# A change to a kernel

A Trainium2 kernel in Tile. Each change is traced through the code before it is run; then its result is given, and at the end why.

## The inputs

From the reference program:

~~~python
D_MODEL = 1024
BATCH = 1
SEQ = 256
DEPTH = 2
GRID_W = 64
CTX_LEN = 256
Q_BLOCK = 128
ROPE_THETA = 10000.0
NORM_EPS = 1e-6
N_MOD = 6
GQA_HEADS = 8
GQA_KV_HEADS = 2
GQA_GROUP = GQA_HEADS // GQA_KV_HEADS
GQA_HEAD_DIM = 64
GQA_WIDTH = GQA_HEADS * GQA_HEAD_DIM
LRU_WIDTH = 512
LRU_BLOCKS = 8
LRU_BLOCK_W = LRU_WIDTH // LRU_BLOCKS
CONV_WIDTH = 4
CONV_PAD = (1, 2)
LRU_C = 8.0
MLA_HEADS = 8
MLA_NOPE = 64
MLA_ROPE = 32
MLA_V = 64
MLA_Q_LORA = 384
MLA_KV_LORA = 256
MLA_WIDTH = MLA_HEADS * MLA_V
N_BRANCHES = 3
IN_WIDTHS = (GQA_WIDTH, GQA_KV_HEADS * GQA_HEAD_DIM, GQA_KV_HEADS * GQA_HEAD_DIM, LRU_WIDTH, LRU_WIDTH,
             MLA_Q_LORA, MLA_KV_LORA, MLA_ROPE, N_BRANCHES * D_MODEL)
IN_WIDTH = sum(IN_WIDTHS)
N_EXPERTS = 16
N_GROUPS = 4
EXPERTS_PER_GROUP = N_EXPERTS // N_GROUPS
TOPK_GROUPS = 1
GROUP_SCORE_TOPK = 2
TOP_K = 2
EXPERT_FF = 512
ROUTED_SCALE = 1.0
kernel_name = 'hybrid_gqa_rglru_mla_moe_prefix'
~~~

The reference program's inputs, by name, type and shape:

~~~text
x: float32 [1, 256, 1024]
c: float32 [1, 1024]
ctx: float32 [1, 256, 1024]
c_ctx: float32 [1024]
w_mod: float32 [2, 1024, 6144]
b_mod: float32 [2, 6144]
norm_mix: float32 [2, 1024]
norm_ffn: float32 [2, 1024]
w_in: float32 [2, 1024, 5536]
gqa_q_norm: float32 [2, 64]
gqa_k_norm: float32 [2, 64]
conv_w: float32 [2, 4, 512]
conv_b: float32 [2, 512]
lru_w_a: float32 [2, 2, 8, 64, 64]
lru_b_a: float32 [2, 2, 512]
lru_w_i: float32 [2, 2, 8, 64, 64]
lru_b_i: float32 [2, 2, 512]
lru_lam: float32 [2, 2, 512]
mla_q_a_norm: float32 [2, 384]
mla_w_qb: float32 [2, 384, 768]
mla_kv_a_norm: float32 [2, 256]
mla_w_kvb: float32 [2, 256, 1024]
w_branch_attn: float32 [2, 512, 1024]
w_branch_lru: float32 [2, 512, 1024]
w_branch_mla: float32 [2, 512, 1024]
w_out: float32 [2, 1024, 1024]
router_w: float32 [1024, 16]
router_bias: float32 [16]
moe_w_gate: float32 [2, 16, 1024, 512]
moe_w_up: float32 [2, 16, 1024, 512]
moe_w_down: float32 [2, 16, 512, 1024]
final_norm: float32 [1024]
~~~

## The kernel

This version passes the check below. Parts that the changes do not touch are left out, as marked.

~~~python
# ... lines 1 to 4 stand in the diff
import concourse.bass as bass
import concourse.tile as tile
from concourse import mybir
from concourse.bass import ds
F32 = mybir.dt.float32
F32R = mybir.dt.float32r
BF = mybir.dt.bfloat16
I32 = mybir.dt.int32
AF = mybir.ActivationFunctionType
OP = mybir.AluOpType
# ... lines 15 to 17 left out
D = 1024
KC = D // 128
NL = 2
EPS = 1e-6
NE = 16
# ... lines 23 to 25 left out
WG = 2048
SPLIT = 512
NS = 2
ND = NE - NS
# ... lines 30 to 32 left out
MADE = ((0,), (1,), (2,), (3,), (4,), (5, 6), (7, 8), (9, 10), (12, 13), (0, 11), (15,), (14,))
HALF = {p: (b, i) for b in range(5, 10) for i, p in enumerate(MADE[b])}
KEPT = (4, 8)
ROWS = {b: 128 * i for i, b in enumerate((0, 9, 1, 2, 3, 5, 6, 7, 10, 11))}
NROW = 128 * len(ROWS)
PROW = [ROWS.get(p, 0) if p < 5 else ROWS.get(HALF[p][0], 0) + 64 * HALF[p][1] for p in range(ND)]
PCAP = [0 if (p if p < 5 else HALF[p][0]) in KEPT else n for p, n in enumerate(DCAP)]
LISTED = (11, 10, 5, 1), (6, 2, 9, 0), (7, 3, 4, 8)
N0 = (5, 4)
NW = (4, 6, 6)
# ... lines 43 to 57 left out
class Net:
    def __init__(self, tc, ins, out, ctx):
        self.tc, self.nc, self.I, self.out, self.ctx = tc, tc.nc, ins, out, ctx
        e = ctx.enter_context
        self.const = e(tc.tile_pool(name="const", bufs=1))
        self.small = e(tc.tile_pool(name="small", bufs=4))
        self.wp = e(tc.tile_pool(name="wp", bufs=4))
        self.ps = e(tc.tile_pool(name="ps", bufs=1, space=PSUM))
# ... lines 66 to 72 stand in the diff
    def c(self, name):
        o, w = _OFF[name]
        return self.cp[:, o:o + w]
    def acc(self):
        return self.ps.tile([128, 512], F32, name="acc", bufs=4)
    def at(self):
        return self.ps.tile([128, 512], F32, name="at", bufs=2)
    def tp(self):
        return self.ps.tile([128, 512], F32, name="tp", bufs=2)
    def load(self, src, k):
# ... lines 83 to 85 left out
        w = self.wp.tile([128, WG], F32, name="w")
# ... lines 87 to 91 left out
    def copy(self, out, in_):
        self.flip ^= 1
        if self.flip:
            self.nc.scalar.copy(out, in_)
        else:
            self.nc.vector.tensor_copy(out, in_)
# ... lines 98 to 100 left out
    def fill(self):
        self.credit += self.rate
        while self.credit >= 1:
            self.credit -= 1
            next(self.units, None)
    def drain(self):
        for _ in self.units:
            pass
    @contextmanager
    def in_order(self, engine):
        bb = self.nc.cur_bb.bb
        n = len(bb.instructions)
        yield
        ins = [i for i in bb.instructions[n:] if i.engine == engine]
        for a, b in zip(ins, ins[1:]):
            self.tc.add_manual_dep(b, a.name, mybir.DependencyInfo(mybir.DependencyClass.NoSync,
                                                                   mybir.DependencyReason.DATA), reason="in_order")
    def mm3(self, acc, ah, al, bh, bl, start, stop):
        nc = self.nc
        nc.tensor.matmul(acc, ah, bh, start=start, stop=False)
        nc.tensor.matmul(acc, ah, bl, start=False, stop=False)
        nc.tensor.matmul(acc, al, bh, start=False, stop=stop)
    def rstd(self, ss, n, width, out=None):
        nc = self.nc
        v = self.small.tile([128, 8], F32, name="rv")
        r = self.small.tile([128, 8], F32, name="rr") if out is None else out
# ... lines 127 to 129 left out
    def split(self, src):
# ... lines 131 to 134 left out
        nc.scalar.copy(h, src)
        nc.vector.tensor_sub(l, src, h.bitcast(F32))
        return h, l
    def proj_pairs(self, parts, lh, ll, evac):
        n = parts[0][0].shape[2]
        kc = sum(h.shape[1] for h, _ in parts)
        for pair in ((2, 3), (0, 1)):
            accs = {t: self.acc() for t in pair}
            kk = 0
            for h, l in parts:
                for k in range(h.shape[1]):
                    for t in pair:
# ... lines 147 to 151 left out
            for t in pair:
# ... lines 153 to 158 left out
    def proj_tok(self, ws, lh, ll, tiles, evac, first=0, pre=()):
        accs = {t: self.acc() for t in tiles}
        n = ws[0].shape[2]
        kc = sum(w.shape[1] for w in ws)
# ... lines 163 to 165 left out
        for w in ws:
            for k0 in range(0, w.shape[1], step):
                h, l = pre.pop(0) if pre else self.split(w[:, k0:min(k0 + step, w.shape[1])])
                for k in range(h.shape[1]):
                    for t in tiles:
                        a = slice((t - first) * 128, (t - first + 1) * 128)
# ... lines 172 to 176 left out
    def proj_ch(self, w, hh, hl, t0, bank=None):
        nc = self.nc
        a = (bank or self.acc)()
# ... lines 180 to 189 left out
    def setup(self):
# ... lines 191 to 208 left out
        self.xd = self.dr.tile([512, D], F32, name="xd")
        self.h2d = self.dr.tile([512, D], F32, name="h2d")
        self.yd = self.dr.tile([NROW + 1, D], F32, name="yd")
        self.hp4, self.hn4, self.hba, self.hbi = (const.tile([128, 16], F32, name=n)
                                                  for n in ("hp4", "hn4", "hba", "hbi"))
        with self.pool("setup", side="right") as T:
# ... lines 215 to 221 left out
            nc.scalar.activation(x, z, AF.Exp, scale=-1.0)
# ... lines 223 to 237 left out
    def mod_steps(self, l, g):
# ... lines 239 to 241 left out
        ps = self.at() if (l, g) == (0, 1) else self.acc()
# ... lines 243 to 261 left out
        if g:
            X = self.const.tile([128, 2, 8], F32, name=f"mod{l}{g}")
# ... lines 264 to 291 left out
    def first_in(self, hp, hh, hl):
        nc = self.nc
        xT = hp.tile([128, 8, 512], F32, name="xT")
# ... lines 295 to 304 left out
        def turn(t):
            x = xs[t]
            self.norm_x(x, x, hp.tile([128, D], F32, name="junk"))
            for k0 in (0, 4):
                tp = self.tp()
                for k in range(4):
                    nc.tensor.transpose(tp[:, k * 128:(k + 1) * 128], x[:, (k0 + k) * 128:(k0 + k + 1) * 128],
                                        self.ident)
                self.copy(xT[:, k0:k0 + 4, t * 128:(t + 1) * 128], tp.rearrange("p (k q) -> p k q", q=128))
# ... lines 314 to 336 left out
        def parts(n, w, k, m):
# ... lines 338 to 450 left out
    def gqa_in(self, l, G, T, hh, hl, tiles, pre):
# ... lines 452 to 460 left out
        gs = G.tile([128, 64], F32, name="gs")
# ... lines 462 to 516 left out
        if l:
            qs = []
            self.proj_tok(pre[0], hh, hl, tiles, lambda *a: qs.append(a), pre=pre[1])
            pairs = self.proj_pairs(self.split_kv(l), hh, hl, put_kv)
# ... lines 521 to 627 left out
    def mla_in(self, l, M, T, hh, hl, tiles):
# ... lines 629 to 650 left out
        def flip(src, n, nt, g, dh, dl):
# ... lines 652 to 666 left out
    def mla_half(self, l, half, T, tiles, om):
# ... lines 668 to 686 left out
        def flip(src, dst, tl):
# ... lines 688 to 715 left out
    def branch(self, l, b, o, T, th, m, mh=None, ml=None, ws=None):
# ... lines 717 to 741 left out
    def after_mix(self, l, XP, tiles, mh, ml, x, h2, ws, oh=None):
        nc = self.nc
        nt = len(tiles)
        rt = self.routing_tiles(XP, l, nt)
        rw = self.c("rw").rearrange("p (k e) -> p k e", e=NE)
        with self.pool("am", side="left" if l else "right") as T:
            G = {}
            xT = {1: T.tile([128, 8, 256], F32, name="xT")} if l else {}
            def rows(s):
# ... lines 751 to 762 left out
                full = [128, 8, NE]
# ... lines 764 to 771 left out
            ssq = {}
            def proj(s, n):
                cols = slice(n * 512, (n + 1) * 512)
                def put(t, a):
# ... lines 776 to 778 left out
                    if n == 0:
                        ssq[t] = self.small.tile([128, 2], F32, name="ssq")
                    nc.scalar.activation(y, x[t][:, cols], AF.Square, accum_out=ssq[t][:, n:n + 1])
                self.proj_tok(ws[n], mh, ml, (2 * s, 2 * s + 1), put, tiles[0])
            def flip(s, n):
                if s not in xT:
                    xT[s] = T.tile([128, 8, 256], F32, name="xT")
# ... lines 786 to 862 left out
    def routing_tiles(self, pool, l, nt):
# ... lines 864 to 868 left out
        if l == 0:
            r["idx"] = pool.tile([128, 12], I32, name="ridx")
            r["idx1"] = pool.tile([128, 1], I32, name="ridx1")
            r["tok"] = pool.tile([128, len(KEPT), 4], F32, name="rtok")
            r["ws"] = pool.tile([128, len(KEPT)], F32, name="rws")
# ... lines 874 to 879 left out
            r["slot"] = pool.tile([128, NE // 2], I32, name="rslot")
        return r
    def choose(self, T, rt, lg, i0):
# ... lines 883 to 888 left out
        nc.scalar.activation(th, lg, AF.Tanh, scale=0.5)
# ... lines 890 to 923 left out
        pr, w1, w2, tot = tl("pr", NE), tl("w1", 1), tl("w2", 1), tl("tot", 1)
        V.tensor_mul(pr, o1, sc)
        V.tensor_reduce(w1, pr, axis=AX.X, op=OP.add)
        V.tensor_mul(pr, o2, sc)
        V.tensor_reduce(w2, pr, axis=AX.X, op=OP.add)
        V.tensor_add(tot, w1, w2)
        V.reciprocal(tot, tot)
        V.tensor_mul(rt["w1"][:, t2], w1, tot)
        V.tensor_mul(rt["w2"][:, t2], w2, tot)
        if "idx" not in rt:
            V.tensor_mul(rt["we"], o1, rt["w1"].to_broadcast([128, 2, NE]))
            V.tensor_mul(pr, o2, rt["w2"].to_broadcast([128, 2, NE]))
# ... lines 936 to 952 left out
    def parts(self, T, w, out):
# ... lines 954 to 960 left out
    def found(self, T, ps, idx, tok=None, ws=None):
# ... lines 962 to 978 left out
        fg, on, po1, wv = (big[:, o + i * nb:o + (i + 1) * nb] for i in range(4))
# ... lines 980 to 986 left out
        V.tensor_tensor_scan(po1, on, fl1, 0.0, op0=OP.mult, op1=OP.add)
# ... lines 988 to 1009 left out
    def slot_tokens(self, T, out, src, idx):
        V = self.nc.vector
        f4 = None
        for i, s in enumerate(src):
# ... lines 1014 to 1023 left out
        V.tensor_copy(idx, f)
# ... lines 1025 to 1029 left out
    def slots(self, T, P, rt):
# ... lines 1031 to 1034 left out
        def listed(P, bs, ranks):
            ps = self.at()
            outs = [ps[:, 10 * i:10 * i + (5 * len(MADE[b]) if b in KEPT else 2)] for i, b in enumerate(bs)]
            for b, o in zip(bs, outs):
                self.tokens(marked(P, ranks(b)), o, tw[b] if b in KEPT else self.toki)
            for b, o in zip(bs, outs):
                i = KEPT.index(b) if b in KEPT else None
                self.found(P, o, rt["idx"][:, b:b + 1],
                           *(() if i is None else (rt["tok"][:, i], rt["ws"][:, i:i + 1])))
# ... lines 1044 to 1061 left out
        full = [128, ND, ND]
        V.scalar_tensor_tensor(ky, cn, float(NE), self.c("adj"), op0=OP.mult, op1=OP.add)
        kd = ky[:, NS:]
        V.tensor_tensor(cm, kd[:, None, :].to_broadcast(full), kd[:, :, None].to_broadcast(full), op=OP.is_gt)
        V.tensor_reduce(rk, cm, axis=AX.X, op=OP.add)
        V.tensor_tensor(pm, rk[:, :, None].to_broadcast(full), self.c("iota")[:, None, :ND].to_broadcast(full),
                        op=OP.is_equal)
        pt = pm.rearrange("p e q -> p q e")
        V.tensor_tensor(cm, pt, self.c("iota")[:, None, NS:].to_broadcast(full), op=OP.mult)
# ... lines 1071 to 1082 left out
        V.tensor_mul(we, rt["oh1"], rt["w1"].to_broadcast([128, nt, NE]))
        V.tensor_mul(pr, rt["oh2"], rt["w2"].to_broadcast([128, nt, NE]))
        V.tensor_add(we, we, pr)
        o, tw = 0, {}
        for b in KEPT:
            lp = MADE[b]
# ... lines 1089 to 1096 left out
        self.parts(P, pr[:, :, :o], wt[..., 2:])
        tw = {b: wt[:, :, i:i + n] for b, (i, n) in tw.items()}
        def ranks(b):
            p = MADE[b][0]
            return r2 if b == 9 else rt["rm"][:, :, p - ND:p - ND + 1] if b > 9 else rp[:, :, p:p + len(MADE[b])]
# ... lines 1102 to 1104 left out
        T = P
        cap = T.tile([128, NE], F32, name="xcap")
        V.memset(cap[:, :NS], 128.0)
        V.tensor_mul(cm, pm, self.c("dcap")[:, None, :].to_broadcast(full))
        V.tensor_reduce(cap[:, NS:], cm, axis=AX.X, op=OP.add)
        self.extras(0, rt, cn, cap, T.tile([128, XR], F32, name="xp2"))
        base, most = (T.tile([128, NE], F32, name=n) for n in ("xrb", "xrc"))
        for e in range(NS):
            V.memset(base[:, e:e + 1], float(ROWS[11 - e]))
        V.memset(most[:, :NS], 128.0)
        for dst, name in ((base, "prow"), (most, "pcap")):
            V.tensor_mul(cm, pm, self.c(name)[:, None, :].to_broadcast(full))
# ... lines 1117 to 1124 left out
        for i, o in enumerate((rt["oh1"], rt["oh2"])):
# ... lines 1126 to 1130 left out
    def wtile(self):
        p = self.wq[self.wi % len(self.wq)]
        self.wi += 1
        return p.tile([128, WG], F32, name="w")
    def wload(self, src, k):
        w = self.wtile()
        self.nc.sync.dma_start(w, src)
        return w.rearrange("p (k n) -> p k n", k=k)
    def gather(self, T, idx, n, name="xg", bufs=None, src=None):
        xg = T.tile([128, D], F32, name=name, bufs=bufs)
        self.nc.gpsimd.indirect_dma_start(out=xg[:n], out_offset=None, in_=self.h2d if src is None else src,
                                          in_offset=bass.IndirectOffsetOnAxis(ap=idx, axis=0))
        return xg
    def onehot(self, T, cols, name, wt=None):
# ... lines 1145 to 1148 left out
        for t in range(nt):
            for i, (c, s) in enumerate(cols):
                n = s.stop - s.start
                if wt is None:
# ... lines 1153 to 1166 left out
    def pick_early(self, h2, oh):
        nc = self.nc
        tps = [self.tp(), self.tp()]
        for t in range(4):
            for i, tp in enumerate(tps):
# ... lines 1172 to 1178 left out
    def full_x(self, T):
# ... lines 1180 to 1182 left out
        def put(k0, t3):
            nc.scalar.copy(xh[:, k0:k0 + 4], t3)
            nc.vector.tensor_sub(xl[:, k0:k0 + 4], t3, xh[:, k0:k0 + 4].bitcast(F32))
        return xh, xl, put
    def full_gather(self, T, T2, idx, *name):
        return self.full_turned(T, self.gather(T2, idx, 128, *name))
    def full_turned(self, T, xg):
        nc = self.nc
        xh, xl, put = self.full_x(T)
        for k0 in (0, 4):
            tp = self.tp()
            for k in range(4):
# ... lines 1195 to 1214 stand in the diff
        tp = self.tp()
        for k in range(4):
            nc.tensor.transpose(tp[:, k * 128:(k + 1) * 128], act[:, k * 128:(k + 1) * 128], self.ident)
# ... lines 1218 to 1232 stand in the diff
            for k in range(4):
# ... lines 1234 to 1251 stand in the diff
        nc = self.nc
        tp = self.tp()
        for k in range(4):
            nc.tensor.transpose(tp[:, k * 64:(k + 1) * 64], act[64:, k * 128:(k + 1) * 128], self.ident[64:, 64:])
        return nc.vector.tensor_copy(aT[:, :, 64 * j:64 * j + 64], tp[:, :256].rearrange("p (k q) -> p k q", q=64))
    def outputs(self, aT, wd, acc, turns=False):
        ya = []
        for k, n in [(k, n) for n in range(2) for k in range(4)] if turns else [(k, n) for k in range(4) for n in range(2)]:
            if k == 0:
                ya.append(acc())
            for j, w in enumerate(wd):
                self.nc.tensor.matmul(ya[n][64 * j:64 * j + 64], aT[:, k, 64 * j:64 * j + 64],
                                      w[k // 2][:, k % 2, n * 512:(n + 1) * 512],
                                      start=k == 0, stop=k == 3, tile_position=(0, 64 * j))
        return ya
    def places(self, T, cols, wt):
# ... lines 1268 to 1274 left out
        nc.scalar.copy(ot, tp[:, :n * 128].rearrange("p (t q) -> p t q", t=n))
# ... lines 1276 to 1280 left out
        for i, (_, s) in enumerate(cols):
            nc.vector.tensor_copy(w[s], a[s, i:i + 1])
        return ot, w
    def weighted(self, yh, yl, ya, w):
        nc = self.nc
        for n in range(2):
            nc.scalar.activation(yh[:, n], ya[n], AF.Copy, scale=w)
            nc.vector.scalar_tensor_tensor(yl[:, n], ya[n], w, yh[:, n].bitcast(F32), op0=OP.mult, op1=OP.subtract)
    def gated(self, T, y, ya, w, gate):
# ... lines 1290 to 1296 stand in the diff
    def spread(self, ot, tok):
        self.nc.vector.tensor_tensor(ot, self.c("place")[:, None].to_broadcast([128, 4, 128]),
                                     tok[:, :, None].to_broadcast([128, 4, 128]), op=OP.is_equal)
        return ot
    def scatter(self, ys, put, bank):
        for t in (2, 3, 0, 1):
            for n in range(2):
                a = bank()
                for i, (yh, yl, ot) in enumerate(ys):
                    self.nc.tensor.matmul(a, ot[:, t], yh[:, n], start=i == 0, stop=False)
                    self.nc.tensor.matmul(a, ot[:, t], yl[:, n], start=False, stop=i == len(ys) - 1)
                put(t, n, a)
                yield
    NAMES = ("moeg", "moeu", "moed")
    def expert_loads(self, l, wq):
        self.wi, self.wq, self.loaded = 0, wq, collections.deque()
        gu, dn = self.NAMES[:2], self.NAMES[2:]
        if l:
            order = [(m, e) for e in range(0, NE + 2, 2) for m, e in (*((m, e) for m in gu), *((m, e + i - 2) for i in range(2) for m in dn),
                                                                     *((m, e + 1) for m in gu)) if 0 <= e < NE]
        else:
            order = [(m, e) for e in range(NS) for m in self.NAMES]
        return (self.wload(self.I[m][l, e, h], 2 if m in dn else 4) for m, e in order for h in range(2))
    def early(self, n):
        for _ in range(n):
            self.loaded.append(next(self.granules))
    def loads(self, n):
        return [self.loaded.popleft() if self.loaded else next(self.granules) for _ in range(n)]
    def expert_at(self, l, e, names=NAMES):
        return [[self.wload(self.I[m][l][ds(e, 1), h].rearrange("a p n -> p (a n)"), 2 if m == "moed" else 4)
                 for h in range(2)] for m in names]
    def moe0(self, rt, x, h2, hs, wa):
        nc = self.nc
        eng = [mybir.EngineType.SP]
        with ExitStack() as st:
            e = st.enter_context
            w2, T = e(self.pool("w2", N0[1])), e(self.pool("moe", 2))
            self.wq += [w2] * N0[1]
# ... lines 1335 to 1346 stand in the diff
                c = x[t][:, n * 512:(n + 1) * 512]
                nc.vector.tensor_add(c, c, a)
# ... lines 1349 to 1375 stand in the diff
                place(k0, t3)
            next(slots)
            for t in (2, 3):
                nc.gpsimd.dma_start(self.h2d[t * 128:(t + 1) * 128], h2[t])
            xg = self.gather(T, rt["idx1"], 128, "yh", 1)
            zero = T.tile([128, D], F32, name="yl", bufs=1)
            nc.vector.memset(zero[0:1], 0.0)
            nc.gpsimd.dma_start(self.yd[NROW:NROW + 1], zero[0:1])
# ... lines 1384 to 1454 stand in the diff
                for i in range(2):
# ... lines 1456 to 1470 stand in the diff
            X = e(self.pool("ex"))
            ctl = rt["ctl"]
            cnt = self.counter(T2)
            self.wi, self.wq = 0, [w2] * N0[1] + [wa] * 5
            n = nc.values_load(ctl[0:1, 0:1], min_val=0, max_val=XB[0])
            with self.tc.For_i(0, n, 1) as i:
                ex = nc.values_load(ctl[0:1, ds(i + 1, 1)], engines=eng, min_val=0, max_val=NE - 1)
                wx = self.expert_at(0, ex)
# ... lines 1479 to 1481 left out
                tw = X.tile([128, 4, 5], BF, name="xtw")
                ix, ws, tok = X.tile([128, 1], I32, name="ix"), X.tile([128, 1], F32, name="xw"), X.tile([128, 4], F32, name="xt")
                nc.vector.tensor_tensor(oh, self.c("place")[:, None].to_broadcast(fs), rc.to_broadcast(fs), op=OP.is_equal)
                nc.vector.tensor_copy(tw[..., :2], self.toki)
                self.parts(X, wc.rearrange("p t o -> p (t o)"), tw[..., 2:])
                ps = self.at()[:, :5]
                self.tokens(oh, ps, tw)
# ... lines 1489 to 1498 stand in the diff
    def counter(self, T):
        cnt = T.tile([128, 1], F32, name="cnt", bufs=1)
        self.nc.vector.memset(cnt, 0.0)
        return cnt
    def extra(self, T, rt, cnt, *weights):
        V = self.nc.vector
        ls = rt["ls"]
# ... lines 1506 to 1517 left out
        for i, src in enumerate((rt["rm"],) + weights):
            out.append(T.tile([128, nt, 1], F32, name=f"ex{i}", bufs=1))
# ... lines 1520 to 1522 left out
        return out
    def moe1(self, rt, x):
        nc = self.nc
        V = nc.vector
        self.spx.close()
        At, Bt = self.modAB[1, 2], self.modAB[1, 1]
        with ExitStack() as st:
# ... lines 1530 to 1536 stand in the diff
                for i in range(4):
                    k = k0 + i
                    a, b = At[:, 1, k:k + 1], Bt[:, 1, k:k + 1]
                    if i % 2:
                        nc.scalar.activation(xT[:, k], t3[:, i], AF.Identity, scale=a, bias=b)
                    else:
                        V.tensor_scalar(xT[:, k], t3[:, i], a, b, op0=OP.mult, op1=OP.add)
            def inputs(cols):
                xT = T.tile([128, 8, 128], F32, name="xT")
                r = rt["r"].rearrange("p (t o) -> p t o", o=1)
                for k0, t3 in self.pick(x, self.onehot(T, cols, "oh", [r] * len(cols)), self.tp):
                    put(xT, k0, t3)
                return xT
            def fetch(xg, idx):
                nc.gpsimd.indirect_dma_start(out=xg, out_offset=None, in_=self.h2d,
                                             in_offset=bass.IndirectOffsetOnAxis(ap=idx, axis=0))
            def fetched(xT, xg):
                for k0 in (0, 4):
                    tp = self.tp()
                    for k in range(4):
                        nc.tensor.transpose(tp[:, k * 128:(k + 1) * 128], xg[:, (k0 + k) * 128:(k0 + k + 1) * 128],
                                            self.ident)
                    put(xT, k0, tp.rearrange("p (k q) -> p k q", q=128))
                    yield
            def gated(ya, w, m):
                yh, yl = (T.tile([128, 2, 512], F32R, name=f"y{p}", bufs=1) for p in "hl")
                for n in range(2):
                    c = slice(n * 512, (n + 1) * 512)
                    yo = T.tile([128, 512], F32, name="act", bufs=3)
                    V.scalar_tensor_tensor(yo[:m], ya[n][:m], w[:m], g2[:m, c], op0=OP.mult, op1=OP.mult)
                    nc.scalar.copy(yh[:m, n], yo[:m])
                    V.tensor_sub(yl[:m, n], yo[:m], yh[:m, n].bitcast(F32))
                return yh, yl
            def add(y, ot, m, last):
                for t in range(2):
                    for n in range(2):
                        r = res[t][n] if m == 128 else self.at()
                        for i, v in enumerate(y):
                            nc.tensor.matmul(r, ot[:m, t], v[:m, n], start=m < 128 and i == 0, stop=last and i == 1)
# ... lines 1576 to 1582 left out
            fn, order = x[1], ExitStack()
            def gain():
                for n in range(2):
# ... lines 1586 to 1590 left out
                    nc.scalar.copy(fn[:, n * 512:(n + 1) * 512], a)
                    yield
            def out(p, aT, rate, *first):
                ot, w = self.places(T, columns(p), rt["we"][:, :, 2 * p:2 * p + 2])
                dn = self.loads(4)
                y = gated(self.outputs(aT, (dn[:2], dn[2:]), self.at, True), w, 128)
                self.feed(rate, *first, add(y, ot, 128, p == NE // 2 - 1))
            nxt = inputs(columns(0))
            xn = [T.tile([128, D], F32, name=f"y{p}", bufs=1) for p in "hl"]
            nc.scalar.activation(xn[0], x[0], AF.Copy, scale=rt["r"][:, 0:1])
# ... lines 1601 to 1605 left out
            for p in range(NE // 2):
                if 0 < p < NE // 2 - 1:
                    fetch(x[(p + 1) % 2], rt["slot"][:, p + 1:p + 2])
                xT = nxt
                g = self.loads(4)
                if p == 0:
                    act = self.half_in(T, xT[:, :, :64], (g[:2], g[2:]), self.at)
                else:
                    prev, a1 = aT, act
                    act = self.half_in(T, xT[:, :, :64], (g[:2], g[2:]), self.at, lambda: self.turned(prev, a1, 1))
                if p + 1 < NE // 2:
                    nxt = T.tile([128, 8, 128], F32, name="xT")
                if p:
                    out(p - 1, aT, 0.13, fetched(nxt, x[(p + 1) % 2]) if p + 1 < NE // 2 else gain())
                g = self.loads(4)
                if p == 0:
                    res = [[self.acc(), self.acc()] for _ in x]
                    for t, xt in enumerate(x):
                        for n in range(2):
                            nc.tensor.matmul(res[t][n], self.ident, xt[:, n * 512:(n + 1) * 512], start=True, stop=False)
                    fetch(x[1], rt["slot"][:, 1:2])
                aT, a0 = T.tile([128, 4, 128], F32, name="aT", bufs=1), act
                act = self.half_in(T, xT[:, :, 64:], (g[:2], g[2:]), self.at, lambda: self.turned(aT, a0, 0))
                self.drain()
                if p == 0:
                    for _ in fetched(nxt, x[1]):
                        pass
                    self.slots1(T, rt, T.tile([128, D], F32, name="yl", bufs=1))
                    order.enter_context(self.in_order(mybir.EngineType.PE))
            self.turned(aT, act, 1)
            out(p, aT, 0)
            self.drain()
            order.close()
# ... lines 1639 to 1641 left out
            with self.tc.For_i(0, n, 1) as i:
                ex = nc.values_load(ctl[0:1, ds(i + 1, 1)], engines=[mybir.EngineType.SP], min_val=0, max_val=NE - 1)
                ws = self.expert_at(1, ex)
                rc, wc = self.extra(T, rt, cnt, rt["we"])
                cols = [(rc, slice(0, 128))]
                aT = T.tile([128, 4, 128], F32, name="aT", bufs=1)
                self.slot_tokens(T, self.tp(), [rc], rt["slot"][:, :1])
                fetch(x[0], rt["slot"][:, :1])
                xT = T.tile([128, 8, 128], F32, name="xT")
                for _ in fetched(xT, x[0]):
                    pass
                self.turned(aT, self.half_in(T, xT[:, :, :64], ws, self.at), 0)
                ot, w = self.places(T, cols, wc)
                self.feed(0, add(gated(self.outputs(aT, [ws[2]], self.at), w, 64), ot, 64, True))
                self.drain()
            for t in range(2):
                y = T.tile([128, D], F32, name=("yh", "yl")[t], bufs=1)
                s2 = self.small.tile([128, 2], F32, name="ssq")
                ss = self.small.tile([128, 1], F32, name="ss")
                for n in range(2):
                    yo = T.tile([128, 512], F32, name="act", bufs=3)
                    nc.scalar.activation(yo, res[t][n], AF.Square, accum_out=s2[:, n:n + 1])
# ... lines 1664 to 1667 left out
                r = self.rstd(ss, 1, D)
                nc.scalar.activation(y[:, :512], y[:, :512], AF.Copy, scale=r[:, 0:1])
# ... lines 1670 to 1675 left out
    def pool(self, name, bufs=1, **kw):
        return self.tc.tile_pool(name=name, bufs=bufs, reuse_waits="tile", **kw)
    def layer(self, l, first, mix, hh, hl, pre, finish):
        nc = self.nc
        need_ctx = l == 0
        tiles = list(range(4)) if need_ctx else [2, 3]
        t0 = tiles[0] * 128
        n = 512 - t0
        if l:
            w2 = first.enter_context(self.pool("w2p", NW[0], side="right"))
            self.granules = self.expert_loads(1, [w2] * NW[0])
        mg = ExitStack()
        MT = mg.enter_context(self.pool("mt", 2))
        MM = mg.enter_context(self.pool("mm"))
# ... lines 1690 to 1695 left out
        def ahead(gen, n):
            for _ in range(n):
                ready.append(next(gen))
                yield
        def turn(gen):
            while True:
                yield ready.popleft() if ready else next(gen)
        def pair(pool, b):
            return tuple(pool.tile([128, 4, n], F32R, name=f"o{p}{b}") for p in "hl")
        with self.pool("o0") as O0:
            o0 = pair(O0, 0)
            with self.pool("lruz") as Z:
# ... lines 1708 to 1718 left out
                right = ExitStack()
                o1 = pair(right.enter_context(self.pool("o1", side="right")) if l else MM, 1)
# ... lines 1721 to 1734 left out
        else:
            o2 = pair(mg.enter_context(self.pool("o2")), 2)
        self.feed(FILL[l][2], *rest, self.branch(l, 1, o1, MT, known(1) if l else turn(gates[1]), m))
# ... lines 1738 to 1745 left out
        if l:
            mh, ml = hh[:, :, n:], hl[:, :, n:]
            XP, w2 = (right.enter_context(self.pool(*a, side="right")) for a in (("xp",), ("w2a", NW[1])))
            self.wq += [w2] * NW[1] + [self.wp] * 4
            wb = [self.load(self.I["wb"][l, 2, i], 16) for i in range(2)]
            ws = [self.wout(l, 0)]
            self.early(4)
        else:
            mh, ml, wb = hh, hl, None
            g2 = [MM.tile([128, 4, n], F32, name=f"o{p}1") for p in "hl"]
            ths[2] = [g2[dt // 4][:, dt % 4] for dt in range(8)]
            XP, w2 = (right.enter_context(self.pool(*a, side="right")) for a in (("xp",), ("w2a", N0[0])))
# ... lines 1758 to 1765 left out
        else:
            ws = [self.wout(l, n) for n in range(2)]
# ... lines 1768 to 1792 left out
    def run(self):
        nc = self.nc
        self.setup()
        mix, hh, hl = self.hpair(True)
        with self.pool("hpool") as hp:
            self.mods = (s for l, g in ((0, 1), (0, 2), (1, 0), (1, 1), (1, 2)) for s in self.mod_steps(l, g))
            pre = self.first_in(hp, hh, hl)
        def between(x):
            mix, hh, hl = self.hpair()
            wq = self.load_q(1)
            with self.pool("cmb") as T:
                for t in (2, 3, 0, 1):
                    if t >= 2:
                        nc.sync.dma_start(self.xd[t * 128:(t + 1) * 128], x[t])
                    if t == 0:
                        pre = wq, [self.split(wq[0][:, k:k + 1]) for k in range(4)]
                    self.next_h(T, x[t], t, 1, hh, hl)
            return mix, hh, hl, pre
        with ExitStack() as first:
            state = self.layer(0, first, mix, hh, hl, pre, between)
            self.layer(1, first, *state, None)
# ... lines 1814 to 1905 left out
def kernel(**inputs):
# ... lines 1907 to 1911 left out
    ins = {n[3:-5]: nc.dram_tensor(n, a.shape, mybir.dt.from_np(a.dtype), kind="ExternalInput").ap()
# ... lines 1913 to 1918 left out
~~~

## The check

Each version is built for the chip and then run in the instruction-level simulator with its race detector on. The run must end, and the outputs must be finite and agree with the reference within bounds. A version can fail by a data race, a semaphore race, a deadlock, NaN or inf, wrong values, a read of memory that it has not written, or a refusal by the build. The simulator fills memory that was never written with NaN and refuses most reads of bytes that still belong to an earlier tile. Tile gives a tile its slot at its first write; tiles of one tag take their slots in the order in which the code first writes them, while other ready work may be reordered; a deadlock over slots is found when the kernel is built. The race detector takes semaphore waits and drains, with what follows from them, as order. Queue order serves between TensorE's matmuls and transposes, except in the row-tile case below; on another engine it does not order a compute instruction's write after an earlier compute instruction's read, whatever the distance. It also counts as data races, when nothing orders them, two engines on one PSUM bank and 32-partition quadrant, reads included; two matmuls from different row tiles of one tiling mode into one bank and quadrant; and two Pool instructions in which different Q7 cores both read or both write the same 16 partitions, the cores being counted from each operand's start partition. A wait on an engine's compute instruction covers its earlier compute instructions. Most reads of SBUF or PSUM bytes last written under another tensor's name are refused, padding included.

## Change 1, to the kernel above

~~~diff
--- before.py
+++ after.py
@@ -1,4 +1,5 @@
 import collections
+import functools
 import itertools
 import math
 from contextlib import ExitStack, contextmanager
@@ -66,7 +67,7 @@
         self.dr = e(tc.tile_pool(name="dr", bufs=1, space=DRAM))
         self.spx = ExitStack()
         self.sp = self.spx.enter_context(self.pool("split", 4))
-        self.flip, self.acts = 0, 2
+        self.flip = 0
         self.modAB, self.norms = {}, {}
         self.units, self.rate, self.credit = iter(()), 0, 0
         self.ready = collections.deque()
@@ -1195,20 +1196,23 @@
                 nc.tensor.transpose(tp[:, k * 128:(k + 1) * 128], xg[:, (k0 + k) * 128:(k0 + k + 1) * 128], self.ident)
             put(k0, tp.rearrange("p (k q) -> p k q", q=128))
         return xh, xl
-    def full_in(self, T, x, ws, acc):
+    def full_in(self, T, x, ws, acc, mid=None, late=None):
         nc = self.nc
         xh, xl = x
         ga, ua = acc(), acc()
-        for a, w2 in ((ga, ws[0]), (ua, ws[1])):
+        for i, (a, w2) in enumerate(((ga, ws[0]), (ua, ws[1]))):
             for k in range(8):
+                for call in {4: (mid,), 10: (late,)}.get(8 * i + k, ()):
+                    if call:
+                        call()
                 h, lo = self.split(w2[k // 4][:, k % 4:k % 4 + 1])
                 self.mm3(a, xh[:, k], xl[:, k], h[:, 0], lo[:, 0], k == 0, k == 7)
                 self.fill()
-        act = T.tile([128, 512], F32, name="act")
+        act = T.tile([128, 512], F32, name="act", bufs=3)
         nc.scalar.activation(act, ga, AF.Silu)
         nc.vector.tensor_mul(act, act, ua)
         return act
-    def down(self, T, act, wd, acc):
+    def full_middle(self, T, act):
         nc = self.nc
         ah = T.tile([128, 4, 128], F32R, name="ah", bufs=1)
         al = T.tile([128, 4, 128], F32R, name="al", bufs=1)
@@ -1218,15 +1222,17 @@
         t3 = tp.rearrange("p (k q) -> p k q", q=128)
         nc.scalar.copy(ah, t3)
         nc.vector.tensor_sub(al, t3, ah.bitcast(F32))
+        return ah, al
+    def down(self, T, middle, wd, acc):
+        ah, al = middle
         ya = [acc(), acc()]
         for k in range(4):
             for n in range(2):
                 h, lo = self.split(wd[k // 2][:, k % 2:k % 2 + 1, n * 512:(n + 1) * 512])
                 self.mm3(ya[n], ah[:, k], al[:, k], h[:, 0], lo[:, 0], k == 0, k == 3)
         return ya
-    def half_gather(self, T, idx):
-        nc = self.nc
-        xg = self.gather(T, idx, 128)
+    def half_turned(self, T, xg):
+        nc = self.nc
         xT = T.tile([128, 8, 128], F32, name="xT", bufs=1)
         for k0 in (0, 4):
             tp = self.tp()
@@ -1234,18 +1240,19 @@
                 nc.tensor.transpose(tp[:, k * 128:(k + 1) * 128], xg[:, (k0 + k) * 128:(k0 + k + 1) * 128], self.ident)
             self.copy(xT[:, k0:k0 + 4], tp.rearrange("p (k q) -> p k q", q=128))
         return xT
-    def half_in(self, T, xT, ws, acc, mid=None):
+    def half_in(self, T, xT, ws, acc, mid=None, late=None):
         nc = self.nc
         a = acc()
         for k in range(8):
-            if k == 4 and mid:
-                mid()
+            for call in {4: (mid,), 6: (late,)}.get(k, ()):
+                if call:
+                    call()
             for i in range(2):
                 nc.tensor.matmul(a[i * 64:i * 64 + 64], xT[:, k], ws[i][k // 4][:, k % 4], start=k == 0, stop=k == 7,
                                  tile_position=(0, i * 64))
                 self.fill()
                 self.fill()
-        act = T.tile([128, 512], F32, name="act", bufs=self.acts)
+        act = T.tile([128, 512], F32, name="act", bufs=3)
         self.made = (nc.scalar.activation(act[64:], a[:64], AF.Silu), nc.vector.tensor_mul(act[64:], act[64:], a[64:]))
         return act
     def turned(self, aT, act, j):
@@ -1290,7 +1297,7 @@
         nc = self.nc
         yh, yl = y
         for n in range(2):
-            yo = T.tile([128, 512], F32, name="act")
+            yo = T.tile([128, 512], F32, name="act", bufs=3)
             nc.vector.scalar_tensor_tensor(yo, ya[n], w, gate[:, n * 512:(n + 1) * 512], op0=OP.mult, op1=OP.mult)
             done = nc.scalar.copy(yh[:, n], yo), nc.vector.tensor_sub(yl[:, n], yo, yh[:, n].bitcast(F32))
         return done
@@ -1335,12 +1342,11 @@
             S = e(self.pool("sl"))
             P = hs.enter_context(self.pool("pk", side="right"))
             slots = self.slots(S, P, rt)
-            todo = []
             def pair(h, l):
                 return tuple(T.tile([128, 2, 512], F32R, name=n, bufs=b) for n, b in (h, l))
             def put1(t, n, a):
                 c = slice(n * 512, (n + 1) * 512)
-                z = T.tile([128, 512], F32, name="act")
+                z = T.tile([128, 512], F32, name="act", bufs=3)
                 nc.vector.tensor_mul(z, a, g2[t // 2][:, c])
                 (nc.vector if n else nc.gpsimd).tensor_tensor(x[t][:, c], x[t][:, c], z, op=OP.add)
             def put2(t, n, a):
@@ -1349,27 +1355,22 @@
                 if n:
                     self.norms[t] = self.norm_r(x[t], junk)
             staged = itertools.cycle(("yh", "yl"))
-            def out(*new):
-                for f, b in todo:
-                    ya = f()
-                    if b in KEPT:
-                        i = len(kept)
-                        if i:
-                            w = wa.tile([128, WG], F32, name="w").bitcast(F32R).rearrange("p (a n c) -> p a n c", a=2, n=2)
-                            y = w[:, 0], w[:, 1]
-                        else:
-                            y = pair(("yh", 1), ("yl", 1))
-                        kept.append(y)
-                        gated[:] = self.gated(T, y, ya, rt["ws"][:, i:i + 1], gate[b])
-                    elif b is not None:
-                        y = T.tile([128, 2, 512], F32, name=next(staged), bufs=1)
-                        for n in range(2):
-                            nc.scalar.copy(y[:, n], ya[n])
-                        nc.scalar.dma_start(self.yd[ROWS[b]:ROWS[b] + 128], y.rearrange("p n c -> p (n c)"))
-                todo[:] = new
+            def out(ya, b):
+                if b in KEPT:
+                    i = len(kept)
+                    if i:
+                        w = wa.tile([128, WG], F32, name="w").bitcast(F32R).rearrange("p (a n c) -> p a n c", a=2, n=2)
+                        y = w[:, 0], w[:, 1]
+                    else:
+                        y = pair(("yh", 1), ("yl", 1))
+                    kept.append(y)
+                    gated[:] = self.gated(T, y, ya, rt["ws"][:, i:i + 1], gate[b])
+                else:
+                    y = T.tile([128, 2, 512], F32, name=next(staged), bufs=1)
+                    for n in range(2):
+                        nc.scalar.copy(y[:, n], ya[n])
+                    nc.scalar.dma_start(self.yd[ROWS[b]:ROWS[b] + 128], y.rearrange("p n c -> p (n c)"))
             kept, gate, gated = [], {}, []
-            def full(act, wd, b):
-                return lambda: self.down(T, act, wd, self.acc), b
             xh, xl, place = self.full_x(T)
             next(slots)
             for k0, t3 in rt["pick"]:
@@ -1384,71 +1385,89 @@
             ws = self.loads(6)
             act = self.full_in(T, (xh, xl), (ws[:2], ws[2:4]), self.acc)
             xh, xl = self.full_turned(T, xg)
-            ya = self.down(T, act, ws[4:], self.acc)
+            ya = self.down(T, self.full_middle(T, act), ws[4:], self.acc)
             slots.send((P, T.tile([128, D], F32, name="yl", bufs=1)))
             hs.close()
             T2 = e(self.pool("moe2", 2))
             pk = ExitStack()
             P = pk.enter_context(self.pool("pk2"))
-            out((lambda: ya, 11))
-            out()
+            out(ya, 11)
             ws = self.loads(6)
             act = self.full_in(T, (xh, xl), (ws[:2], ws[2:4]), self.acc)
-            out(full(act, ws[4:], 10))
             for _ in range(2):
                 slots.send(P)
             pk.close()
-            pairs, parts = {}, {}
+            out(self.down(T, self.full_middle(T, act), ws[4:], self.acc), 10)
             def expert(p):
                 return nc.values_load(rt["perm"][0:1, p:p + 1], engines=eng, min_val=0, max_val=NE - 1)
-            downs = {}
-            def half(act, b, i):
-                def run():
-                    if b not in parts:
-                        parts[b] = T2.tile([128, 4, 128], F32, name="aT", bufs=1), []
-                    aT, w = parts[b]
-                    self.made += (self.turned(aT, act, i),)
-                    w.append(i)
-                    return self.outputs(aT, [downs[q][0] for q in MADE[b]], self.acc) if len(w) == 2 else None
-                return run
+            seen, todo = [], []
             for p in ORDER:
+                for b in ([HALF[p][0]] if p in HALF else []) + ([p] if p < 5 else []):
+                    todo.append((p, b, b not in seen))
+                    seen.append(b)
+            got, ins, exs, downs, mids = {}, {}, {}, {}, {}
+            def fetch(b):
+                got[b] = self.gather(T2, rt["idx"][:, b:b + 1], 128)
+            def inputs(b):
+                ins[b] = self.full_turned(T, got[b]) if b < 5 else self.half_turned(T2, got[b])
+            def turn(p, b, act):
+                if b < 5:
+                    mids[b] = self.full_middle(T, act)
+                    return
+                if b not in mids:
+                    mids[b] = T2.tile([128, 4, 128], F32, name="aT", bufs=1)
+                self.made += (self.turned(mids[b], act, HALF[p][1]),)
+            def weights(b):
+                for q in MADE[b]:
+                    if q not in downs:
+                        downs[q] = self.expert_at(0, exs[q], self.NAMES[2:])[0]
+            def finish(p, b, last):
+                if not last:
+                    return
+                weights(b)
+                out(self.down(T, mids[b], downs[p], self.acc) if b < 5 else
+                    self.outputs(mids[b], [downs[q] for q in MADE[b]], self.acc), b)
+            fetch(todo[0][1])
+            inputs(todo[0][1])
+            order = ExitStack()
+            before = None
+            for n, (p, b, first) in enumerate(todo):
+                if n == 1:
+                    order.enter_context(self.in_order(mybir.EngineType.PE))
                 if p == 2:
                     with self.pool("sl2") as S:
                         slots.send(S)
-                ex = expert(p)
-                ws = self.expert_at(0, ex, self.NAMES[:2])
-                first = p in HALF and HALF[p][0] not in pairs
-                if first:
-                    ex0 = p, ex
+                if p not in exs:
+                    exs[p] = expert(p)
+                    ws = self.expert_at(0, exs[p], self.NAMES[:2])
+                late = None
+                if n + 1 < len(todo) and todo[n + 1][2]:
+                    fetch(todo[n + 1][1])
+                    late = functools.partial(inputs, todo[n + 1][1])
+                mid = before and functools.partial(turn, *before[:2], before[3])
+                if b < 5:
+                    act = self.full_in(T, ins[b], ws, self.acc, mid, late)
                 else:
-                    for q, v in ([ex0] if p in HALF else []) + [(p, ex)]:
-                        downs[q] = self.expert_at(0, v, self.NAMES[2:])
-                new = []
-                if p == KEPT[0]:
-                    w = self.wtile()
-                    g2 = [w[:, s * D:(s + 1) * D] for s in range(2)]
+                    i = HALF[p][1]
+                    act = self.half_in(T, ins[b][:, :, 64 * i:64 * i + 64], ws, self.acc, mid, late)
+                if b == KEPT[1] and first:
+                    g2 = [T2.tile([128, D], F32, name="xg") for _ in range(2)]
                     for s in range(2):
                         self.mod_row(g2[s], 0, 2, 2, s)
-                if p < 5:
-                    act = self.full_in(T, self.full_gather(T, T2, rt["idx"][:, p:p + 1]), ws, self.acc)
-                    new.append(full(act, downs[p][0], p))
-                if p in HALF:
-                    b, i = HALF[p]
-                    if first:
-                        pairs[b] = self.half_gather(T2, rt["idx"][:, b:b + 1])
-                    act = self.half_in(T, pairs[b][:, :, 64 * i:64 * i + 64], ws, self.acc)
-                    new.append((half(act, b, i), None if first else b))
-                out(*new)
-                if p == KEPT[0]:
                     gs = self.wtile()
-                    for i, q in enumerate(KEPT):
-                        fl = self.small.tile([128, 2], F32, name="ssq")
-                        gate[q] = gs[:, i * D:(i + 1) * D]
-                        nc.vector.tensor_copy(fl[:, 0:1], rt["idx"][:, q:q + 1])
-                        nc.vector.tensor_scalar(fl[:, 1:2], fl[:, 0:1], 256.0, None, op0=OP.is_ge)
-                        nc.vector.tensor_scalar(fl[:, 0:1], fl[:, 0:1], 256.0, None, op0=OP.is_lt)
-                        nc.vector.tensor_scalar(gate[q], g2[0], fl[:, 0:1], None, op0=OP.mult)
-                        nc.vector.scalar_tensor_tensor(gate[q], g2[1], fl[:, 1:2], gate[q], op0=OP.mult, op1=OP.add)
+                    with self.tc.issue_after(self.made[1].ins):
+                        for i, q in enumerate(KEPT):
+                            fl = self.small.tile([128, 2], F32, name="ssq")
+                            gate[q] = gs[:, i * D:(i + 1) * D]
+                            nc.vector.tensor_copy(fl[:, 0:1], rt["idx"][:, q:q + 1])
+                            nc.vector.tensor_scalar(fl[:, 1:2], fl[:, 0:1], 256.0, None, op0=OP.is_ge)
+                            nc.vector.tensor_scalar(fl[:, 0:1], fl[:, 0:1], 256.0, None, op0=OP.is_lt)
+                            nc.vector.tensor_scalar(gate[q], g2[0], fl[:, 0:1], None, op0=OP.mult)
+                            nc.vector.scalar_tensor_tensor(gate[q], g2[1], fl[:, 1:2], gate[q], op0=OP.mult, op1=OP.add)
+                if before:
+                    finish(*before[:3])
+                before = p, b, b < 5 or not first, act
+            weights(before[1])
             ys = {t: [] for t in (2, 3, 0, 1)}
             for t in ys:
                 w = wa.tile([128, WG], F32, name="w")
@@ -1456,15 +1475,20 @@
                     ys[t].append(w[:, i * D:(i + 1) * D])
                     nc.gpsimd.indirect_dma_start(out=ys[t][i], out_offset=None, in_=self.yd,
                                                  in_offset=bass.IndirectOffsetOnAxis(ap=rt["row"][:, i, t:t + 1], axis=0))
-            out()
-            for t, (y1, y2) in ys.items():
-                with ExitStack() as after:
-                    for i in (self.made[0], self.made[-1]) if t >= 2 else gated:
-                        after.enter_context(self.tc.issue_after(i.ins))
-                    nc.scalar.activation(y1, y1, AF.Copy, scale=rt["w1"][:, t])
-                    nc.vector.scalar_tensor_tensor(y1, y2, rt["w2"][:, t], y1, op0=OP.mult, op1=OP.add)
-                    nc.vector.tensor_mul(y1, y1, g2[t // 2])
-                    nc.vector.tensor_add(x[t], x[t], y1)
+            def total(t):
+                y1, y2 = ys[t]
+                nc.scalar.activation(y1, y1, AF.Copy, scale=rt["w1"][:, t])
+                nc.vector.scalar_tensor_tensor(y1, y2, rt["w2"][:, t], y1, op0=OP.mult, op1=OP.add)
+                nc.vector.tensor_mul(y1, y1, g2[t // 2])
+                nc.vector.tensor_add(x[t], x[t], y1)
+            turn(*before[:2], before[3])
+            with ExitStack() as after:
+                for i in (self.made[0], self.made[-1]):
+                    after.enter_context(self.tc.issue_after(i.ins))
+                for t in (2, 3):
+                    total(t)
+            finish(*before[:3])
+            order.close()
             ot = T2.tile([128, 8, 128], F32R, name="xT", bufs=1)
             last = [y + (self.spread(ot[:, 4 * i:4 * i + 4], rt["tok"][:, i]),) for i, y in enumerate(kept)]
             self.load_ahead(*((self.I["wq"][1, i], 4) for i in range(2)), (self.I["wkv"][1], 8))
@@ -1489,10 +1513,12 @@
                 self.found(X, ps, ix, tok, ws)
                 act = self.full_in(T, self.full_gather(T, T2, ix, "yg", 1), wx, self.acc)
                 y = pair(("xh", 2), ("xl", 2))
-                self.weighted(*y, self.down(T, act, wx[2], self.acc), ws)
+                self.weighted(*y, self.down(T, self.full_middle(T, act), wx[2], self.acc), ws)
                 ot = self.spread(T.tile([128, 4, 128], F32R, name="ot", bufs=1), tok)
                 self.feed(0, self.scatter([(*y, ot)], put1, self.at))
                 self.drain()
+            for t in (0, 1):
+                total(t)
             junk = T2.tile([128, D], F32, name="yg", bufs=1)
             self.feed(0, self.scatter(last, put2, self.acc))
             self.drain()
@@ -1530,7 +1556,6 @@
             e = st.enter_context
             w2, T = e(self.pool("w2", NW[2])), e(self.pool("moe", 2))
             self.wq += [w2] * NW[2]
-            self.acts = 3
             g2 = T.tile([128, D], F32, name="g2", bufs=1)
             self.mod_row(g2, 1, 2, 2, 1)
             def put(xT, k0, t3):
~~~

### Trace

1. The hunks in order.
- `import functools`; `self.acts` removed. No memory.
- `full_in`: hooks `mid` at step 4, `late` at step 10; tag "act" gets `bufs=3`.
- `down` split into `full_middle` (tags "ah", "al", one "tp") and `down` (two "acc").
- `half_gather` becomes `half_turned`; `half_in` gains `late` at k=6; "act" `bufs=3` there, in `gated` and `put1`.
- `out(ya, b)` runs at once; writes `yd`, "yh"/"yl", `wa` "w".
- Block 10 is stored after `pk.close()`.
- Main loop rebuilt over `todo`; PE `in_order` from n=1; `g2` moves from `wtile()` to two "xg" tiles of `T2`; gates move to block 8's first job.
- `total(2)`, `total(3)` before the last `finish`; `total(0)`, `total(1)` after the `For_i`.
- `moe1` loses `self.acts = 3`; `half_in` already has 3.

2. Space and tag consistency. Every printed "act" tile has `bufs=3`. Pool "moe" grows by 512×4 = 2048 bytes per partition. "moe2" does not grow: "xg" keeps 2 slots of 4096 bytes. The SBUF total cannot be formed from the printed lines.

3. The job list. `HALF` maps 5,6→5; 7,8→6; 9,10→7; 12,13→8; 0,11→9. Jobs: five full ones (b=p=0..4) and ten halves; p=0 gives (0,9) then (0,0), sharing `ws`. The line defining `ORDER` is left out. In the passing code `g2` and the gates appear at `p == KEPT[0]`, and `gated` needs `gate[4]` and `gate[8]`, so 4 and block 8 finish late.

4. "xg" slots against `g2`. `g2 = [T2.tile([128, D], F32, name="xg") for _ in range(2)]` takes both slots, and they are read by `total(0)`, `total(1)` after the dynamic loop and by `put1` inside it. Does a later "xg" tile need a slot? `fetch(todo[n + 1][1])` runs at the top of trip n, before `g2` is made. At block 8's first job the next job's gather is already written; `g2[0]` waits for `got[8]`'s release and `g2[1]` for the next gather's, both read by transposes in `late`, earlier in program order. A gather after that trip would wait on `g2` for ever. It occurs only if two or more new blocks follow block 8's first job. With an order ending 12, 4, 13 or 4, 12, 13 none occurs; the passing `out` (`i = len(kept)`, `rt["ws"][:, i]`) needs block 4 stored before block 8. The loop's gather uses name "yg". The printed lines show no cycle here; `ORDER` decides.

5. `gate` availability. `out(.., 4)` needs `gate[4]`. Order 12, 4, 13: gates at job 12, `finish(4)` at the end of job 13: defined. Order 4, 12, 13: the gate block precedes `if before: finish(...)` in job 12, which finishes 4: defined as well.

6. "acc" slots (4) under PE order. Full job after full job: `ga`, `ua` take two; `mid` and `late` use only "tp"; `act` frees both through Silu and `tensor_mul`; `finish` takes two for `ya`. Peak 4. The next job's `ga` reuses the slot freed by the previous `act` ops, which need only earlier matmuls. Half jobs take one, `outputs` two. No wait points forward in PE order.

7. "tp" (2 slots): each tile is transposed and evacuated at once by `put`, `copy` or `tensor_sub`. The evacuation target is the question.
- "xT" `bufs=1`: `half_turned` for the next block in `late`. If the current job is a half job reading "xT" at k=6,7 and the next is a new half block, the copy into the new "xT" waits for k=6,7 matmuls. First four transposes take tp slot A, the next four slot B; neither needs the copies to finish, provided both slots free up. Then k=6,7 run, "xT" is released and copies proceed. The previous tp user, `turned` at k=4, is evacuated into "aT". No cycle. If block halves are split around a full job (12, 4, 13), no new half block enters between, given the single "aT".
- "xh"/"xl": lines left out; `pair(("xh", 2), ("xl", 2))` shows 2 buffers, so `late` in a full job writes the other slot.
- `put` on ScalarE/VectorE for the new "xh" sits among the `split` ops; it waits on its transposes and on work earlier in program order.

8. The stalled copies in 7: a copy blocked on "xT" waits for matmuls k=6,7, which need weight DMAs and earlier ScalarE and VectorE work, but not the blocked copies. Tile schedules the write once the slot frees. Closed.

9. "ah"/"al" `bufs=1` and "aT" `bufs=1`. `turn` of job n−1 runs in `mid` of job n; `finish` of n−1 at the end of job n; the next `full_middle` comes in job n+1 at the earliest, after `down` in PE order. For "aT": a new block's first `turn` follows its predecessor's `outputs`, since the predecessor's `finish` runs at the latest at the end of the new block's first job. Both halves of "aT" are written before `outputs` (`last` true only on the second half).

10. "act" count. `act(n−1)` is released in `mid` of job n, `act(n)` is then written, `gated` takes two `yo` in turn: slots rotate with `act(n)` live and two free. Three suffice. `before[3]` is read under its own name.

11. Weight slots. `weights(b)` now loads down matrices in `finish`, after the next job's gate/up loads. At most: 4 tiles for job n, then up to 4 down tiles, then 4 for job n+1. Set by set (a job's gate and up tiles, a block's down tiles), weight tiles are allocated in PE consumption order except `gs` and (0,9)/(0,0) sharing; `self.wq` holds at least the 4+5 slots of `N0`. `downs[0]` is held between blocks 0 and 9; how many allocations pass in its pool depends on `ORDER`. The four `wa` tiles for `ys` and the `kept[1]` tile: `weights(before[1])` precedes them, so down loads do not queue behind `ys`. `ys[0]`, `ys[1]` now live across the `For_i`, whose `self.wq = [w2] * N0[1] + [wa] * 5` with `wi = 0` gives six loads: four in `w2`, two in `wa`. Live in `wa` then: `kept[1]`, two `ys` tiles, two loop tiles = 5, matching `[wa] * 5` = `N0[0]`. `gs` is released after `gated`; `ys[2]`, `ys[3]` by `total`. At the last `finish`: four `ys` allocated, `kept[1]` needs a fifth slot or one freed by `total(2)`, which precedes it. If `gs` or block 8's downs sit in `wa`, `total(2)`, `total(3)` free two slots without needing `finish`. The gathers `ys` need `yd` stores of non-kept blocks, all finished earlier, but need slots possibly held by last-job weights, freed by PE independently of `ys`. The old `g2` weight tile is gone, one slot less demand.

12. Values. `x[t]` receives `total`, `put1`, `put2` additions; only the order changes. `put2` computes `norm_r` at n=1, after `total(0)`, `total(1)`, which stand before the last `scatter`. `ys` rows for kept blocks use `pcap` 0 as before. `turned` transposes from partitions 64+ alternate with other row tiles only into separate "tp" tiles.

13. Ordering edges. `issue_after(self.made[1].ins)` and `in_order` point backward in program order. `mod_row` lines are left out; its matmuls, if any, fall in program order too.

14. Weighing. No fault follows from the printed lines. Possible ones, ranked: a slot deadlock ("xg" or `wa`) depending on `ORDER`; SBUF overflow from 2048 bytes. The riskiest new access is `g2` holding both "xg" slots; it is closed by `fetch(todo[n + 1][1])` standing before the `g2` line, with the loop gathering under "yg". The forecast is a pass.

Verdict before the run: it passes the check (chance of passing: 66 in 100).

### Result

The version passed the check.

## Why change 1 passed

A near version deadlocked:

~~~text
DeadlockException: Deadlock detected!
Tile w_8311 (needed by I-8281, BassTileLoopBlock from kernel.py::1498) is waiting for a slot of tag 'w' (without tag= or offset=, a tile's tag is its name) of pool 'w2a' (bufs=5); only 4 of that tag's slots are held (by w_7787, w_8190, w_8197, w_8244), but this control-flow block can't start until as many are free as its body uses.
Tile w_9275 (needed by I-9276, InstDMACopy from kernel.py::88) is waiting for a slot of tag 'w' (without tag= or offset=, a tile's tag is its name) of pool 'wp' (bufs=4); all of that tag's slots are held by w_8256, w_8258, w_8260, w_9205.
[cut]
~~~

From that version to this one (the hunks that bear on the fault; one other is left out):

~~~diff
--- before.py
+++ after.py
@@ -1439,9 +1441,4 @@
                     exs[p] = expert(p)
                     ws = self.expert_at(0, exs[p], self.NAMES[:2])
-                if p == KEPT[0]:
-                    w = self.wtile()
-                    g2 = [w[:, s * D:(s + 1) * D] for s in range(2)]
-                    for s in range(2):
-                        self.mod_row(g2[s], 0, 2, 2, s)
                 late = None
                 if n + 1 < len(todo) and todo[n + 1][2]:
@@ -1454,17 +1451,22 @@
                     i = HALF[p][1]
                     act = self.half_in(T, ins[b][:, :, 64 * i:64 * i + 64], ws, self.acc, mid, late)
+                if b == KEPT[1] and first:
+                    g2 = [T2.tile([128, D], F32, name="xg") for _ in range(2)]
+                    for s in range(2):
+                        self.mod_row(g2[s], 0, 2, 2, s)
+                    gs = self.wtile()
+                    with self.tc.issue_after(self.made[1].ins):
+                        for i, q in enumerate(KEPT):
+                            fl = self.small.tile([128, 2], F32, name="ssq")
+                            gate[q] = gs[:, i * D:(i + 1) * D]
+                            nc.vector.tensor_copy(fl[:, 0:1], rt["idx"][:, q:q + 1])
+                            nc.vector.tensor_scalar(fl[:, 1:2], fl[:, 0:1], 256.0, None, op0=OP.is_ge)
+                            nc.vector.tensor_scalar(fl[:, 0:1], fl[:, 0:1], 256.0, None, op0=OP.is_lt)
+                            nc.vector.tensor_scalar(gate[q], g2[0], fl[:, 0:1], None, op0=OP.mult)
+                            nc.vector.scalar_tensor_tensor(gate[q], g2[1], fl[:, 1:2], gate[q], op0=OP.mult, op1=OP.add)
                 if before:
                     finish(*before[:3])
                 before = p, b, b < 5 or not first, act
-                if p == KEPT[0]:
-                    gs = self.wtile()
-                    for i, q in enumerate(KEPT):
-                        fl = self.small.tile([128, 2], F32, name="ssq")
-                        gate[q] = gs[:, i * D:(i + 1) * D]
-                        nc.vector.tensor_copy(fl[:, 0:1], rt["idx"][:, q:q + 1])
-                        nc.vector.tensor_scalar(fl[:, 1:2], fl[:, 0:1], 256.0, None, op0=OP.is_ge)
-                        nc.vector.tensor_scalar(fl[:, 0:1], fl[:, 0:1], 256.0, None, op0=OP.is_lt)
-                        nc.vector.tensor_scalar(gate[q], g2[0], fl[:, 0:1], None, op0=OP.mult)
-                        nc.vector.scalar_tensor_tensor(gate[q], g2[1], fl[:, 1:2], gate[q], op0=OP.mult, op1=OP.add)
+            weights(before[1])
             ys = {t: [] for t in (2, 3, 0, 1)}
             for t in ys:
~~~

The tightest place is pool 'w2a' (bufs=5, likely `wa`) at the `For_i` of `moe0`. The rule comes from the near version's message: there the `For_i` could not start until slots of that tag were free for the tiles that its body takes.

The body loads 3×2 = 6 weight tiles. With `self.wi, self.wq = 0, [w2] * N0[1] + [wa] * 5`, four go to `w2` and two to `wa`. The change moves `total(0)` and `total(1)` behind the loop, so `ys[0]`, `ys[1]` and the tile of `kept[1]` stay live: 3 + 2 = 5, with no spare slot.

The line that keeps this count is `g2 = [T2.tile([128, D], F32, name="xg") for _ in range(2)]`. The near version took `g2` from `w = self.wtile()`. `put1` reads it inside the loop and `total` after it, so it is not freed before the loop. The message shows four slots held (w_7787, w_8190, w_8197, w_8244), likely `g2`, the two `ys` tiles and `kept[1]`. One slot is free, two are needed. The wait on 'wp' is likely a consequence.

The kernel before the change had the same `wtile()` line. There all four `ys` tiles were summed before the loop, which left at most two held. A run on the chip: not run.

The trace in hindsight. The forecast was right. Step 11 decided it: three held tiles plus two loop tiles fill five slots, and "the old `g2` weight tile is gone". Step 14 named the "xg" slots as riskiest; the near run failed on `wa`.

Step 4 is false in "only if two or more new blocks follow": one suffices, as in 12, 13, then a new block, whose gather is issued in job 13, after `g2`. Its claim that the next job's gather is already written fails for its own order 4, 12, 13, where job 13 starts no new block. The closure in step 14 covers only a gather issued at the top of block 8's first job; that none comes later rests on `ORDER`.

Steps 3, 4, 5, 7 and 11 rested on the left-out `ORDER`, step 7 also on the "xh"/"xl" lines, step 13 on `mod_row`. The pass settles these doubts and the 2048 bytes of step 2: no late "xg" gather blocks, and SBUF fits.

To carry over. When a change moves the last read of a tile from before a `For_i` to after it, count per tag the tiles live across the loop plus the tiles its body takes, and compare the sum with `bufs`. Include long-lived tiles that a rotating allocator such as `wtile()` may place in that pool.
